# A change to a kernel

A Trainium2 kernel in Tile for eight cores. Each change is traced through the code before it is run; then its result is given, and at the end why.

## The inputs

From the reference program:

~~~python
D_MODEL = 2048
BATCH = 1
SEQ = 256
DEPTH = 2
GRID_W = 64
CTX_LEN = 256
EXPAND = 2
D_INNER = EXPAND * D_MODEL
A_WIDTH = D_INNER // 2
H_A = 8
DV_A = A_WIDTH // H_A
DK_A = DV_A // 2
QK_WIDTH = H_A * DK_A
B_WIDTH = D_INNER - A_WIDTH
G_B = 8
GB_DIM = B_WIDTH // G_B
EVEN_IN = 2 * QK_WIDTH + 2 * A_WIDTH + 2 * B_WIDTH
C_WIDTH = D_INNER
ODD_IN = 4 * C_WIDTH
CONV_W = 3
CHUNK = 128
ROPE_BASE = 10000.0
EPS = 1e-6
N_EVEN = (DEPTH + 1) // 2
N_ODD = DEPTH // 2
kernel_name = "hybrid_retnet_fnet_shortconv_prefix_dit"
_drawn_inputs = setup_float32
def setup_float32(seed: int = 0) -> dict:
    key = jax.random.key(0)
    ks = jax.random.split(key, 15)
    def nrm(k, shape, scale):
        return jax.random.normal(k, shape, jnp.float32) * scale
    base = jnp.asarray(np.log(-np.log1p(-2.0 ** (-5.0 - np.arange(H_A)))), jnp.float32)
    return {
        'x': nrm(ks[0], (BATCH, SEQ, D_MODEL), 1.0),
        'c': nrm(ks[1], (BATCH, D_MODEL), 1.0),
        'ctx': nrm(ks[2], (BATCH, CTX_LEN, D_MODEL), 1.0),
        'c_ctx': nrm(ks[3], (D_MODEL,), 1.0),
        'ada_w': nrm(ks[4], (DEPTH, D_MODEL, 3 * D_MODEL), 0.5 * D_MODEL ** -0.5),
        'ada_b': nrm(ks[5], (DEPTH, 3 * D_MODEL), 0.02),
        'norm_w': 1.0 + nrm(ks[6], (DEPTH, D_MODEL), 0.02),
        'ev_w_in': nrm(ks[7], (N_EVEN, D_MODEL, EVEN_IN), D_MODEL ** -0.5),
        'ret_decay_logit': base[None, None, :] + nrm(ks[8], (N_EVEN, 2, H_A), 0.1),
        'fno_w': nrm(ks[9], (N_EVEN, G_B, GB_DIM, GB_DIM), GB_DIM ** -0.5),
        'ev_w_out': nrm(ks[10], (N_EVEN, D_INNER, D_MODEL), D_INNER ** -0.5),
        'od_w_in': nrm(ks[11], (N_ODD, D_MODEL, ODD_IN), D_MODEL ** -0.5),
        'conv_w': nrm(ks[12], (N_ODD, CONV_W, C_WIDTH), CONV_W ** -0.5),
        'od_w_out': nrm(ks[13], (N_ODD, C_WIDTH, D_MODEL), C_WIDTH ** -0.5),
        'final_norm_w': 1.0 + nrm(ks[14], (D_MODEL,), 0.02),
    }
def setup_float32(seed=0):
    import zlib
    import numpy as np
    out = dict(_drawn_inputs(seed))
    spreads = {}
    factors = {'norm_w': 4.967, 'final_norm_w': 2.785}
    for name, (base, spread) in spreads.items():
        noise = np.random.default_rng([zlib.crc32(name.encode()), seed]).standard_normal(out[name].shape)
        drawn = base * np.exp(spread * noise) if base else spread * noise
        out[name] = __import__('jax').numpy.asarray(drawn.astype(out[name].dtype))
    for name, factor in factors.items():
        out[name] = (out[name] * factor).astype(out[name].dtype)
    return out
def setup_inputs():
    return {k: jnp.asarray(v).astype(jnp.bfloat16) for k, v in setup_float32(0).items()}
~~~

## The kernel

This version passes the check below.

~~~python
import numpy as np
import ml_dtypes
import concourse.bass as bass
import concourse.tile as tile
from concourse import mybir
BF = mybir.dt.bfloat16
F32 = mybir.dt.float32
I32 = mybir.dt.int32
ACTF = mybir.ActivationFunctionType
ALU = mybir.AluOpType
AX = ("core_a", "core_b", "hbm")
GROUPS = [list(range(8))]
EPS = 1e-6
WARM = 5
WARM2 = 1
DEPTH = 4
D = 2048
NC = 16
SYNC = mybir.DependencyInfo(mybir.DependencyClass.Sync, mybir.DependencyReason.DATA)
def input_shard_spec():
    return {
        "norm_w": (None, AX),
        "ret_decay_logit": (None, None, AX),
        "fno_w": (None, AX, None, None),
        "conv_w": (None, None, AX),
        "od_w_out": (None, AX, None),
    }
def _consts():
    p = np.arange(128)
    cols = {}
    out = []
    pos = 0
    def add(name, a):
        nonlocal pos
        a = np.asarray(a, np.float32).reshape(128, -1)
        cols[name] = (pos, pos + a.shape[1])
        pos += a.shape[1]
        out.append(a)
    t = np.arange(256)
    inv = 10000.0 ** (-np.arange(32) / 32.0)
    ang = np.concatenate([(t // 64)[:, None] * inv, (t % 64)[:, None] * inv], -1).T
    j = np.arange(2)[None, :] * 128 + p[:, None]
    w = 2 * np.pi * (j[:, :, None] * t[None, None, :] % 256) / 256.0
    add("fh", np.stack([np.cos(w), np.sin(w)], 2)[:, :, :, 0:129])
    add("cos", np.concatenate([np.cos(ang), np.cos(ang)], 0))
    add("sin", np.concatenate([-np.sin(ang), np.sin(ang)], 0))
    return np.concatenate(out, 1).astype(ml_dtypes.bfloat16), cols
def kernel(tc, ins, outs):
    nc = tc.nc
    carr, ccol = _consts()
    cdram = nc.inline_tensor(carr, name="kconst")
    ET = mybir.EngineType
    with tc.sbuf_pool(name="sb", bufs=1) as sb, tc.psum_pool(name="ps", bufs=4) as pp, tc.manual_schedule(
        engines={ET.PE, ET.DVE, ET.Activation, ET.SP, ET.Pool}
    ):
        _body(tc, nc, ins, outs[0], sb, pp, cdram, ccol)
def _body(tc, nc, ins, out, sb, pp, cdram, ccol):
    def T(shape, dt, name, **kw):
        return sb.tile(shape, dt, name=name, **kw)
    def PS(shape=(128, 512), dt=F32):
        return pp.tile(list(shape), dt, name="ps", tag="ps", bufs=4)
    def OP():
        return pp.tile([128, 512], F32, name="op", tag="op", bufs=4)
    def mm(o, lhsT, rhs, start, stop):
        nc.tensor.matmul(o, lhsT, rhs, start=start, stop=stop)
    chain = []
    hold = []
    depths = [6]
    def wl(dst, src):
        depth = depths[0]
        ins_ = nc.sync.dma_start(out=dst, in_=src)
        while hold:
            tc.add_manual_dep(ins_.ins, hold.pop().ins.name, SYNC, reason="exchange first")
        if len(chain) >= depth:
            tc.add_manual_dep(ins_.ins, chain[-depth].ins.name, SYNC, reason="bounded queue")
        chain.append(ins_)
    def load_cols(dst, w, c0, n, pieces=4, mid=None):
        s = w[:, bass.ds(pid * n + c0, n)].rearrange("(k p) n -> p k n", p=128)
        st = NC // pieces
        for i in range(pieces):
            wl(dst[:, i * st : (i + 1) * st, :], s[:, i * st : (i + 1) * st, :])
            if mid and i == 0:
                mid()
    def rms(ss, nm, w=1):
        t = T([128, w], F32, nm)
        u = T([128, w], F32, nm + "e")
        nc.vector.tensor_scalar(u[:], ss, EPS, None, ALU.add)
        nc.gpsimd.tensor_tensor(t[:], u[:], mhalf[:, 0:w], ALU.pow)
        return t
    mhalf = T([128, 2], F32, "mhalf")
    nc.vector.memset(mhalf[:], -0.5)
    wzt = T([128, 3, 512], BF, "wzt", tag="cwr")
    wz = wzt[:, 0, :]
    nc.vector.memset(wz, 0.0)
    epst = T([128, 1], F32, "epst")
    nc.vector.memset(epst[:], EPS)
    holder = {}
    def gather(sem, dst, src, pattern, sizes=None):
        cc = holder["cc"]
        inc = cc.remote_dma_broadcast_einops(dst, src, remote_sem=cc.sems[sem], repeat=pattern, sizes=sizes)
        cc.wait_inc(cc.sems[sem], inc, acquire=[dst])
    def a2a(sem, dst, src, pattern="R (S i) f -> S (R i) f"):
        cc = holder["cc"]
        inc = cc.remote_dma_broadcast_einops(dst, src, remote_sem=cc.sems[sem], rearrange=pattern)
        cc.wait_inc(cc.sems[sem], inc, acquire=[dst])
    mod0 = T([128, 8, 8], F32, "mod0")
    mod1 = T([128, 8, 4], F32, "mod1")
    g0t = T([128, 8, 256], BF, "g0t", tag="gt")
    fnw = T([128, 256], BF, "fnw")
    xall = T([128, 8, NC, 32], BF, "xall", tag="c")
    call = T([128, 8, NC, 32], BF, "call", tag="b")
    rx0 = [T([128, D], BF, f"rx0{h}", tag=f"rx{h}") for h in range(2)]
    h1all = [T([128, 8, NC, 16], BF, f"h1all{h}") for h in range(2)]
    block1 = tc.collective(
        replica_groups=GROUPS, sems=14,
        shared_outs=[
            mod0[:], call[:], g0t[:], mod1[:], fnw[:], rx0[0][:, 0:1024], rx0[0][:, 1024:2048],
            rx0[1][:], *(h1all[h][:, :, 8 * g : 8 * g + 8, :] for h in range(2) for g in range(2)), xall[:, :, 0:8, :], xall[:, :, 8:16, :],
        ],
    )
    holder["cc"] = block1.__enter__()
    brow = T([128, 256], BF, "brow")
    nc.gpsimd.memset(brow[:], 0.0)
    cst = T([128, ccol["sin"][1]], BF, "cst")
    def C(name):
        a, b = ccol[name]
        return cst[:, a:b]
    stage = T([32, 128], BF, "stage")
    stageb = T([16, 128], BF, "stageb")
    xs = T([128, 512], BF, "xs")
    cs0 = T([128, 512], BF, "cs0")
    lgraw = T([128, 2], BF, "lgraw")
    fno = T([128, 2, 256], BF, "fno")
    def shard(name):
        return ins[name][0, bass.ds(pid * 32, 32), :].rearrange("t (g f) -> (t g) f", g=4)
    nc.scalar.dma_start(out=cst[:], in_=cdram[:, :])
    nc.scalar.dma_start(out=fno[:], in_=ins["fno_w"][0, 0].rearrange("(k p) n -> p k n", p=128))
    nc.scalar.dma_start(out=stage[0:16, :], in_=ins["c"][0, :].rearrange("(k p) -> k p", p=128))
    nc.scalar.dma_start(out=stage[16:32, :], in_=ins["c_ctx"][:].rearrange("(k p) -> k p", p=128))
    pid = nc.sync.partition_id()
    def load_xs():
        for h in range(2):
            nc.sync.dma_start(
                out=xs[64 * h : 64 * h + 64, :],
                in_=ins["x"][0, bass.ds(pid * 16 + 128 * h, 16), :].rearrange("t (g f) -> (t g) f", g=4),
            )
    adaw = {}
    def load_bias():
        adab = ins["ada_b"][:, :].rearrange("l (s n) -> (l s) n", s=3)[:, bass.ds(pid * 256, 256)]
        nc.sync.dma_start(out=stageb[0:12, :], in_=adab.rearrange("a (j p) -> a j p", p=128))
        nc.sync.dma_start(out=stageb[12:16, :], in_=ins["norm_w"][:, :].rearrange("l (j p) -> (l j) p", p=128))
    def load_ada(l, s, mid=None, pieces=4):
        adaw[l, s] = T([128, NC, 256], BF, f"ada{l}{s}", tag="ada", bufs=3)
        load_cols(adaw[l, s][:], ins["ada_w"][l], s * D, 256, pieces, mid)
    load_ada(0, 1, load_xs, 2)
    nc.scalar.dma_start(out=lgraw[:], in_=ins["ret_decay_logit"][0, :, 0].partition_broadcast(128))
    load_ada(0, 0, None, 2)
    load_bias()
    win = T([128, NC, 1280], BF, "win", tag="win")
    wi = ins["ev_w_in"][0]
    wu = wi[:, bass.ds(pid * 256 + 6144, 256)].rearrange("(k p) n -> p k n", p=128)
    for i in range(2):
        wl(win[:, 4 * i : 4 * i + 4, 384:640], wu[:, 4 * i : 4 * i + 4, :])
    depths[0] = DEPTH
    def loads2():
        for i in range(2, 4):
            wl(win[:, 4 * i : 4 * i + 4, 384:640], wu[:, 4 * i : 4 * i + 4, :])
        def load_ctx():
            nc.sync.dma_start(out=cs0[:], in_=shard("ctx"))
            nc.sync.dma_start(out=fnr[:], in_=ins["final_norm_w"][bass.ds(pid * 256, 256)].partition_broadcast(16))
        load_cols(win[:, :, 128:384], wi, 2048, 256, mid=load_ctx)
        load_cols(win[:, :, 1024:1280], wi, 8192, 256)
        load_cols(win[:, :, 0:128], wi, 1024, 128, 2)
        load_cols(win[:, :, 640:768], wi, 0, 128, 2)
        load_ada(0, 2)
        load_cols(win[:, :, 768:1024], wi, 4096, 256)
        for k in (2, 3, 0, 1):
            for g in range(2):
                wl(
                    wo0[:, k, g * 1024 : g * 1024 + 1024],
                    ins["ev_w_out"][0][
                        bass.ds(pid * 256 + (k // 2) * 2048 + (k % 2) * 128, 128), g * 1024 : g * 1024 + 1024
                    ],
                )
        nc.sync.dma_start(out=brow[0:1, :], in_=ins["ada_b"][1:2, bass.ds(pid * 256 + 2 * D, 256)])
    fnr = T([16, 256], BF, "fnr")
    wo0 = T([128, 4, D], BF, "wo0", tag="wo")
    identf = T([128, 128], F32, "identf")
    nc.gpsimd.memset(identf[:], 1.0)
    nc.gpsimd.affine_select(
        out=identf[:], in_=identf[:], pattern=[[-1, 128]], compare_op=ALU.is_equal, fill=0.0, base=0,
        channel_multiplier=1,
    )
    blk4 = T([128, 128], F32, "blk4")
    nc.gpsimd.memset(blk4[:], 1.0)
    b4 = blk4[:].rearrange("p (a b) -> p a b", b=4)
    for base, cm, st in ((0, 1, -4), (3, -1, 4)):
        nc.gpsimd.affine_select(
            out=b4, in_=b4, pattern=[[st, 32], [0, 4]], compare_op=ALU.is_ge, fill=0.0, base=base,
            channel_multiplier=cm,
        )
    identb = T([128, 128], BF, "identb")
    nc.vector.tensor_copy(identb[:], identf[:])
    ident = identb[:]
    lnk = T([128, 1], F32, "lnk")
    nc.vector.memset(lnk[:], float(-0.5 * np.log(128.0)))
    rel = T([128, 2, 256], F32, "rel", tag="t2a")
    nc.gpsimd.iota(
        rel[:], [[-128, 2], [1, 256]], base=0, channel_multiplier=-1, allow_small_or_imprecise_dtypes=True
    )
    tio = T([128, 256], F32, "tio", tag="t1a")
    nc.gpsimd.iota(tio[:], [[1, 256]], base=1, channel_multiplier=0, allow_small_or_imprecise_dtypes=True)
    jio = T([128, 2], F32, "jio")
    nc.gpsimd.iota(jio[:], [[128, 2]], base=0, channel_multiplier=1, allow_small_or_imprecise_dtypes=True)
    perm = T([128, 128], BF, "perm")
    prv = T([128, 128], BF, "prv")
    nxt = T([128, 128], BF, "nxt")
    band = T([128, 240], BF, "band")
    blkf = T([128, 128], F32, "blkf")
    nc.vector.memset(prv[:], 0.0)
    nc.vector.memset(nxt[:], 0.0)
    nc.vector.memset(band[:], 0.0)
    id2 = identb[:].rearrange("p (b m) -> p b m", b=2)
    nc.gpsimd.tensor_copy(prv[:].rearrange("p (b m) -> p b m", b=2)[:, :, 1:64], id2[:, :, 0:63])
    nc.gpsimd.tensor_copy(nxt[:].rearrange("p (b m) -> p b m", b=2)[:, :, 0:63], id2[:, :, 1:64])
    nc.gpsimd.tensor_copy(perm[:, 0:64], identb[:, 64:128])
    nc.gpsimd.tensor_copy(perm[:, 64:128], identb[:, 0:64])
    b16 = T([128, 16], F32, "b16")
    nc.vector.tensor_reduce(
        b16[:], identf[:].rearrange("p (g j) -> p j g", j=16), axis=mybir.AxisListType.X, op=ALU.add
    )
    nc.vector.tensor_copy(band[:, 112:128], b16[:])
    nc.vector.tensor_copy(blkf[:].rearrange("p (g j) -> p g j", j=16), b16[:].unsqueeze(1).to_broadcast([128, 8, 16]))
    jio2 = T([128, 2], F32, "jio2")
    nc.vector.tensor_scalar(jio2[:], jio[:], -1.0, 255.0, ALU.mult, ALU.add)
    tio2 = T([128, 256], F32, "tio2", tag="t1b")
    nc.vector.tensor_scalar(tio2[:], tio[:], -1.0, 257.0, ALU.mult, ALU.add)
    relf = rel[:].rearrange("p a b -> p (a b)")
    rneg = T([128, 512], F32, "rneg", tag="t2b")
    nc.vector.tensor_scalar(rneg[:], relf, -1.0, 0.0, ALU.mult, ALU.max)
    warm_act = T([128, 1], F32, "warm_act")
    nc.scalar.activation(warm_act[:], lnk[:], ACTF.Tanh)
    lg = T([128, 2], F32, "lg")
    nc.scalar.activation(lg[:], lgraw[:], ACTF.Exp)
    nc.vector.tensor_scalar(lg[:], lg[:], -1.0, None, ALU.mult)
    RD = float(D) ** -0.5
    def shard_norm(src, dst, nm):
        ss = T([128, 1], F32, nm + "ss")
        sq = T([128, 512], BF, nm + "sq", tag="sq512")
        nc.scalar.activation(sq[:], src[:], ACTF.Square, scale=RD, accum_out=ss[:])
        ps = PS()
        mm(ps[:, 0:1], blk4[:], ss[:], True, True)
        r = rms(ps[:, 0:1], nm + "r")
        nc.vector.tensor_scalar(dst[:], src[:], r[:], None, ALU.mult)
    def shard_T(src, nm):
        pt = PS((128, 512), BF)
        for j in range(4):
            nc.tensor.transpose(pt[:, j * 128 : j * 128 + 128], src[:, j * 128 : j * 128 + 128], ident)
        t = T([128, NC, 32], BF, nm + "T")
        o = t[:].rearrange("p (g j) t -> p j t g", j=4)
        i = pt[:].rearrange("p (j t g) -> p j t g", j=4, g=4)
        nc.vector.tensor_copy(o[:, 0:2], i[:, 0:2])
        nc.scalar.copy(o[:, 2:4], i[:, 2:4])
        return t
    def shard_send(t, dst, sem, c0, c1):
        gather(
            sem, dst[:, :, c0:c1, :].rearrange("p r c t -> p r (c t)"),
            t[:, c0:c1, :].rearrange("p c t -> p (c t)"), "R P F -> S P R F",
        )
    def dummies(n, cols=512):
        w = PS()
        for _ in range(n):
            mm(w[:, 0:cols], wz[:, 0:128], wz[:, 0:cols], True, True)
    dummies(12)
    xn = T([128, 512], BF, "xn")
    shard_norm(xs, xn, "x")
    fh = C("fh").rearrange("p (k s c) -> p k s c", k=2, s=2)
    frev = T([128, 2, 2, 128], BF, "frev", tag="d")
    nc.vector.tensor_copy(frev[:, :, 0, :], fh[:, :, 0, 128:0:-1])
    nc.vector.tensor_scalar(frev[:, :, 1, :], fh[:, :, 1, 128:0:-1], -1.0, None, ALU.mult)
    G = T([128, 2, 2, 256], BF, "G")
    def g_mat(ct, mid=None):
        ps = PS()
        for half in range(2):
            for k in range(2):
                mm(
                    ps[:, half * 256 : half * 256 + 256],
                    frev[:, k, half, :] if ct else fh[:, k, half, 0:128], fno[:, k, :], k == 0, k == 1,
                )
            if mid and half == 0:
                mid()
        nc.scalar.mul(G[:, ct, 0, :], ps[:, 0:256], 1.0 / 256)
        nc.scalar.mul(G[:, ct, 1, :], ps[:, 256:512], -1.0 / 256)
    pst = PS((128, 32), BF)
    nc.tensor.transpose(pst[:, :], stage[:, :], ident[0:32, 0:32])
    dummies(5)
    scT = T([128, NC, 2], BF, "scT")
    vecs = T([128, 16], F32, "vecs")
    scf = T([128, NC], F32, "scf")
    chalf = T([128, 32], F32, "chalf")
    cth = T([128, 32], F32, "cth")
    nc.scalar.activation(cth[:], pst[:, 0:32], ACTF.Tanh, scale=0.5)
    nc.vector.tensor_scalar(chalf[:], pst[:, 0:32], 0.5, None, ALU.mult)
    nc.vector.scalar_tensor_tensor(
        scT[:].rearrange("p k s -> p s k"), cth[:].rearrange("p (s k) -> p s k", s=2), 1.0,
        chalf[:].rearrange("p (s k) -> p s k", s=2), ALU.add, ALU.mult,
    )
    nc.vector.scalar_tensor_tensor(scf[:], cth[:, 0:NC], 1.0, chalf[:, 0:NC], ALU.add, ALU.mult)
    zfb = T([128, 2, 2], F32, "zfb")
    xif = T([128, 2, 256], F32, "xif", tag="t2d")
    dmat = T([128, 512], F32, "dmat", tag="t2c")
    nc.scalar.activation(zfb[:, 0, :], jio2[:], ACTF.Exp, scale=lg[:, 0:1], bias=lnk[:])
    nc.scalar.activation(zfb[:, 1, :], jio[:], ACTF.Exp, scale=lg[:, 1:2], bias=lnk[:])
    nc.scalar.activation(xif[:, 0, :], tio[:], ACTF.Exp, scale=lg[:, 0:1])
    nc.scalar.activation(xif[:, 1, :], tio2[:], ACTF.Exp, scale=lg[:, 1:2])
    xT = shard_T(xn, "x")
    shard_send(xT, xall, 11, 0, 8)
    ps0 = [OP() for _ in range(4)]
    pack0 = T([128, 2, 4], F32, "pack0")
    def gemv0(s, j, lo, hi):
        o = ps0[2 * s + j][:, 0:2]
        for k in range(lo, hi):
            mm(o, adaw[0, s][:, k, j * 128 : j * 128 + 128], scT[:, k, :], k == 0, k == NC - 1)
    for lo in (0, 8):
        for j in range(2):
            gemv0(1, j, lo, lo + 8)
    nc.vector.tensor_scalar(relf, relf, 0.0, lg[:, 0:1], ALU.max, ALU.mult)
    nc.vector.scalar_tensor_tensor(relf, rneg[:], lg[:, 1:2], relf, ALU.mult, ALU.add)
    nc.scalar.activation(dmat[:], relf, ACTF.Exp, bias=lnk[:])
    nc.scalar.activation(warm_act[:], lnk[:], ACTF.Silu)
    for j in range(2):
        gemv0(0, j, 0, 8)
    def vec_T():
        dummies(2)
        pstb = PS((128, 16), BF)
        nc.tensor.transpose(pstb[:, :], stageb[:, :], ident[0:16, 0:16])
        nc.vector.tensor_copy(vecs[:], pstb[:])
    g_mat(0, vec_T)
    dummies(2)
    for j in range(2):
        a = pack0[:, j, 0:2]
        nc.vector.tensor_scalar(a, ps0[2 + j][:, 0:2], 1.0, vecs[:, 2 + j : 3 + j], ALU.add, ALU.add)
        nc.vector.tensor_scalar(a, a, vecs[:, 12 + j : 13 + j], None, ALU.mult)
    for j in range(2):
        gemv0(0, j, 8, NC)
    for j in range(2):
        nc.vector.tensor_scalar(pack0[:, j, 2:4], ps0[j][:, 0:2], vecs[:, j : j + 1], None, ALU.add)
    if True:
        gather(0, mod0[:], pack0[:].rearrange("p a b -> p (a b)"), "R P F -> S P R F")
        hold.append(holder["cc"].last_trigger)
        loads2()
        m0 = mod0[:].rearrange("p r (j v) -> p (r j) v", j=2)
        shard_send(xT, xall, 12, 8, 16)
        own = T([128, 4, 128], BF, "own")
        nc.gpsimd.memset(own[:], 0.0)
        for h in range(2):
            for e in range(2):
                v = own[:, 2 * h + e, :].rearrange("p (g e i) -> p g e i", g=4, e=2)[:, :, e, :]
                nc.gpsimd.memset(v, 1.0)
                nc.gpsimd.affine_select(
                    out=v, in_=v, pattern=[[-1, 4], [-4, 16]], compare_op=ALU.is_equal, fill=0.0, base=-64 * h,
                    channel_multiplier=1,
                )
        g_mat(1)
        dummies(WARM)
        cwr = T([128, 3, 512], BF, "cwr", tag="cwr")
        nc.sync.dma_start(out=cwr[0:1, :, :], in_=ins["conv_w"][:, :, :])
        def modulate(dst, src, v, act):
            for c in range(NC):
                if c in act:
                    nc.scalar.activation(
                        dst(c), src(c), ACTF.Identity, scale=m0[:, c, v : v + 1], bias=m0[:, c, 2 + v : 3 + v],
                    )
                else:
                    nc.vector.tensor_scalar(
                        dst(c), src(c), m0[:, c, v : v + 1], m0[:, c, 2 + v : 3 + v], ALU.mult, ALU.add
                    )
        hx = T([128, NC, 256], BF, "hx", tag="a")
        modulate(
            lambda c: hx[:, c, :].rearrange("p (h r i) -> p r h i", h=2, r=8),
            lambda c: xall[:, :, c, :].rearrange("p r (h i) -> p r h i", h=2), 0, (1, 4, 7, 10, 13),
        )
        vu = T([128, 2, 512], BF, "vu")
        def proj_tok(col, mid=None, at=6):
            ps = [OP(), OP()]
            for k in range(NC):
                if k == at and mid:
                    mid()
                for tt in range(2):
                    mm(
                        ps[tt][:, 0:256], hx[:, k, tt * 128 : tt * 128 + 128], win[:, k, col : col + 256],
                        k == 0, k == NC - 1,
                    )
            return ps
        raw = {}
        def proj_kq(name, col):
            ps = PS()
            for k in range(NC):
                mm(ps[:, 0:256], win[:, k, col : col + 128], hx[:, k, :], k == 0, k == NC - 1)
            raw[name] = T([128, 256], BF, name + "raw")
            nc.scalar.copy(raw[name][:], ps[:, 0:256])
        psu = proj_tok(384)
        for tt in range(2):
            nc.scalar.copy(vu[:, tt, 256:512], psu[tt][:, 0:256])
        psv = proj_tok(128, lambda: shard_norm(cs0, cs0, "c"), 13)
        for tt in range(2):
            nc.scalar.copy(vu[:, tt, 0:256], psv[tt][:, 0:256])
        cwf = cwr[:].rearrange("p w n -> p (w n)")
        nc.gpsimd.partition_broadcast(cwf, cwf[0:1, :])
        A = T([128, 2, 2, 256], BF, "A")
        for ct in range(2):
            ps = PS()
            for tt in range(2):
                mm(
                    ps[:, 0:258].rearrange("p (s c) -> p s c", s=2),
                    vu[:, tt, 256 + ct * 128 : 256 + ct * 128 + 128], fh[:, tt], tt == 0, tt == 1,
                )
            pv = ps[:, 0:258].rearrange("p (s c) -> p s c", s=2)
            nc.scalar.copy(A[:, ct, :, 0:129], pv)
            nc.vector.tensor_copy(A[:, ct, 0, 129:256], pv[:, 0, 127:0:-1])
            nc.vector.tensor_scalar(A[:, ct, 1, 129:256], pv[:, 1, 127:0:-1], -1.0, None, ALU.mult)
        psg = proj_tok(1024, lambda: shard_send(shard_T(cs0, "c"), call, 1, 0, NC), 4)
        sgf = T([128, 512], BF, "sgf")
        for tt in range(2):
            nc.scalar.activation(sgf[:, tt * 256 : tt * 256 + 256], psg[tt][:, 0:256], ACTF.Silu)
        pof = PS()
        for tt in range(2):
            n = 0
            for ct in range(2):
                for half in range(2):
                    mm(
                        pof[:, tt * 256 : tt * 256 + 256],
                        A[:, ct, half, tt * 128 : tt * 128 + 128], G[:, ct, half, :], n == 0, n == 3,
                    )
                    n += 1
        yf = T([128, 512], BF, "yf")
        nc.vector.tensor_tensor(yf[:], pof[:], sgf[:], ALU.mult)
        proj_kq("k", 0)
        hc = T([128, NC, 256], BF, "hc", tag="d")
        modulate(
            lambda c: hc[:, c, :].rearrange("p (r t) -> p r t", r=8), lambda c: call[:, :, c, :], 1, (1, 4, 7, 10, 13)
        )
        proj_kq("q", 640)
        pt = PS((128, 512), BF)
        for k in range(4):
            nc.tensor.transpose(pt[:, k * 128 : k * 128 + 128], yf[:, k * 128 : k * 128 + 128], ident)
        ytf = T([128, 4, 128], BF, "ytf")
        nc.scalar.copy(ytf[:].rearrange("p a b -> p (a b)"), pt[:])
        rot = {}
        pr = {}
        qs = T([128, 2, 256], BF, "qs")
        def rope():
            for name in ("k", "q"):
                pr[name] = PS()
                mm(pr[name][:, 0:256], perm[:], raw[name][:], True, True)
            for name in ("k", "q"):
                t1 = T([128, 256], F32, name + "t1", tag="t1a")
                nc.vector.tensor_tensor(t1[:], raw[name][:], C("cos"), ALU.mult)
                t2 = T([128, 256], F32, name + "t2", tag="t1b")
                nc.vector.tensor_tensor(t2[:], pr[name][:, 0:256], C("sin"), ALU.mult)
                rot[name] = T([128, 256], BF, name + "r")
                nc.vector.tensor_tensor(rot[name][:], t1[:], t2[:], ALU.add)
            for d in range(2):
                nc.vector.tensor_tensor(qs[:, d, :], rot["q"][:], xif[:, d, :], ALU.mult)
        def ada_col(ps, key, j, n):
            for k in range(NC):
                mm(
                    ps[:, n : n + 1], adaw[key][:, k, j * 128 : j * 128 + 128], scT[:, k, 0:1], k == 0, k == NC - 1
                )
        onesb = T([128, 128], BF, "onesb")
        nc.gpsimd.memset(onesb[:], 1.0)
        kcs = T([128, 2, 2, 128], BF, "kcs")
        vc = T([128, 2, 256], BF, "vc")
        sd = T([128, 2, 256], BF, "sd")
        psk = [OP(), OP()]
        for k in range(NC):
            for tt in range(2):
                mm(psk[tt][:, 0:384], hc[:, k, tt * 128 : tt * 128 + 128], win[:, k, 0:384], k == 0, k == NC - 1)
            if k == 5:
                rope()
            if k == 11:
                psa = PS((128, 8))
            if k in (12, 14):
                ada_col(psa, (0, 2), k // 2 - 6, k // 2 - 6)
            if k == 15:
                col0 = T([128, 2], BF, "col0")
                nc.vector.tensor_tensor(col0[:], psa[:, 0:2], vecs[:, 4:6], ALU.add)
                psc = PS()
                for jt in range(2):
                    mm(
                        psc[:, jt * 256 : jt * 256 + 256], rot["k"][:, jt * 128 : jt * 128 + 128], rot["q"][:], True, True
                    )
                nc.vector.tensor_tensor(sd[:].rearrange("p a b -> p (a b)"), psc[:], dmat[:], ALU.mult)
        for tt in range(2):
            for d in range(2):
                nc.vector.tensor_scalar(kcs[:, tt, d, :], psk[tt][:, 0:128], zfb[:, d, tt : tt + 1], None, ALU.mult)
            nc.scalar.copy(vc[:, tt, :], psk[tt][:, 128:384])
        def gate(tt, lo, hi, ps):
            for k in range(lo, hi):
                mm(
                    ps[:, 0:256], hx[:, k, tt * 128 : tt * 128 + 128], win[:, k, 768:1024], k == 0, k == NC - 1
                )
        yc, rso, por = {}, {}, {}
        oss = T([128, 2], F32, "oss")
        sqo = T([128, 256], BF, "sqo")
        def outputs(tt):
            s = slice(tt * 128, tt * 128 + 128)
            por[tt] = PS()
            for jt in range(2):
                mm(por[tt][:, 0:256], sd[:, jt, s], vu[:, jt, 0:256], jt == 0, False)
            for d in range(2):
                mm(por[tt][:, 0:256], qs[:, d, s], st[:, d, :], False, d == 1)
            nc.scalar.activation(
                sqo[:], por[tt][:, 0:256], ACTF.Square, scale=1.0 / 16, accum_out=oss[:, tt : tt + 1]
            )
            rso[tt] = rms(oss[:, tt : tt + 1], f"rso{tt}")
        sgr = {}
        def gate_silu(tt, ps):
            sgr[tt] = T([128, 256], BF, "sgr", tag=f"sgr{tt}")
            nc.scalar.activation(sgr[tt][:], ps[:, 0:256], ACTF.Silu)
        def gate_out(tt):
            yc[tt] = T([128, 256], BF, "ycr", tag=f"ycr{tt}")
            nc.vector.scalar_tensor_tensor(yc[tt][:], por[tt][:, 0:256], rso[tt][:], sgr[tt][:], ALU.mult, ALU.mult)
        def y_T(y, tag, n=4):
            pt = PS((128, n * 128), BF)
            for k in range(n):
                nc.tensor.transpose(pt[:, k * 128 : k * 128 + 128], y[:, k * 128 : k * 128 + 128], ident)
            yt = T([128, n, 128], BF, "yt", tag=tag)
            nc.vector.tensor_copy(yt[:].rearrange("p a b -> p (a b)"), pt[:])
            return yt
        def evac(part, c0, n, ps, gate_):
            return nc.vector.tensor_tensor(
                part[:, c0 : c0 + n], ps[:, 0:n],
                gate_[:, c0 // 256 : (c0 + n) // 256, :].rearrange("p a b -> p (a b)"), ALU.mult,
            )
        def outproj(yt, w, part, gate_, qs_, split=1):
            n = 512 // split
            for c0 in [q * 512 + i * n for q in qs_ for i in range(split)]:
                ps = OP()
                for k in range(4):
                    mm(ps[:, 0:n], yt[:, k, :], w(k)[:, c0 : c0 + n], k == 0, k == 3)
                evac(part, c0, n, ps, gate_)
        def outproj_f(tt, qs_):
            for q in qs_:
                op[tt, q] = OP()
                for k in range(2):
                    mm(op[tt, q][:], ytf[:, 2 * tt + k, :], wo0[:, 2 + k, q * 512 : q * 512 + 512], k == 0, False)
        def outproj_r(yt, part, tt, qs_):
            for q in qs_:
                for k in range(2):
                    mm(op[tt, q][:], yt[:, k, :], wo0[:, k, q * 512 : q * 512 + 512], False, k == 1)
                e = evac(part, q * 512, 512, op[tt, q], g0t)
            return e
        op = {}
        pga = [PS()]
        gate(0, 0, 12, pga[0])
        psr = PS()
        for v in range(2):
            mm(psr[:, v * 128 : v * 128 + 128], col0[:, v : v + 1].to_broadcast([128, 128]), ident, True, True)
        pack0g = T([128, 256], BF, "pack0g")
        nc.scalar.copy(pack0g[:], psr[:, 0:256])
        gather(2, g0t[:], pack0g[:], "R p f -> S p R f")
        gather(13, fnw[:], fnr[:], "R p f -> S (R p) f")
        gate(0, 12, NC, pga[0])
        st = T([128, 2, 256], BF, "st")
        psS = PS()
        for d in range(2):
            for tt in range(2):
                mm(psS[:, d * 256 : d * 256 + 256], kcs[:, tt, d, :], vc[:, tt, :], tt == 0, tt == 1)
        nc.scalar.copy(st[:].rearrange("p a b -> p (a b)"), psS[:])
        gate_silu(0, pga[0])
        pga.append(PS())
        gate(1, 0, 6, pga[1])
        outputs(0)
        gate_out(0)
        outproj_f(0, range(4))
        gate(1, 6, 8, pga[1])
        def sel(q):
            return band[:, 112 - 16 * q : 240 - 16 * q]
        def total(r, base, ps=None, qs_=range(8), last=7):
            if ps is None:
                ps = PS()
                for n, (a, b) in enumerate(base):
                    mm(ps[:, 0:256], a, b, n == 0, False)
            for q in qs_:
                mm(ps[:, 0:256], sel(q), r[:, q * 256 : q * 256 + 256], False, q == last)
            return ps
        def mean_sq(x, nm):
            s2 = T([128, 1], F32, "s2" + nm)
            sq = T([128, 256], BF, "sq" + nm, tag="sq", bufs=2)
            nc.scalar.activation(sq[:], x, ACTF.Square, scale=RD, accum_out=s2[:])
            return s2
        def token_rms(s2, nm):
            ps = PS()
            mm(ps[:, 0:1], blkf[:], s2[:], True, True)
            t = T([128, 1], F32, "tr" + nm)
            u = T([128, 1], F32, "tre" + nm)
            nc.vector.tensor_scalar(u[:], ps[:, 0:1], EPS, None, ALU.add)
            nc.gpsimd.tensor_tensor(t[:], u[:], mhalf[:, 0:1], ALU.pow)
            return t
        def token_rms_act(s2, nm):
            ps = PS()
            mm(ps[:, 0:1], blkf[:], s2[:], True, True)
            t = T([128, 1], F32, "tr" + nm)
            nc.scalar.activation(t[:], ps[:, 0:1], ACTF.Abs_reciprocal_sqrt, bias=epst[:])
            return t
        yt0 = y_T(yc[0], "ytr0", 2)
        gate(1, 8, 10, pga[1])
        part = [T([128, D], BF, f"part0{h}", tag="bd"[h]) for h in range(2)]
        early = outproj_r(yt0, part[0], 0, (0, 1))
        a2a(4, rx0[0][:, 0:1024], part[0][:, 0:1024])
        outproj_r(yt0, part[0], 0, (2, 3))
        a2a(5, rx0[0][:, 1024:2048], part[0][:, 1024:2048])
        gate(1, 10, NC, pga[1])
        gate_silu(1, pga[1])
        outputs(1)
        gate_out(1)
        load_ada(1, 1)
        load_ada(1, 0)
        hold.append(early)
        odc = T([128, NC, 512], BF, "odc", tag="odc")
        odw = ins["od_w_in"][0]
        cgs = odw[:, bass.ds(pid * 512 + 4096, 512)].rearrange("(k p) n -> p k n", p=128)
        def load_cg(lo, hi):
            for i in range(lo, hi):
                wl(odc[:, 2 * i : 2 * i + 2, :], cgs[:, 2 * i : 2 * i + 2, :])
        load_cg(0, 6)
        odx = T([128, NC * 1280], BF, "odx", tag="win")
        odB = odx[:, 0 : NC * 1024].rearrange("p (k n) -> p k n", k=NC)
        zwb = odx[:, NC * 1024 :].rearrange("p (h w n) -> p h w n", h=2, w=4)
        xts = odw[:, bass.ds(pid * 512 + 8192, 512)].rearrange("(k p) n -> p k n", p=128)
        def load_xt(lo, hi):
            for i in range(lo, hi):
                wl(odB[:, 2 * i : 2 * i + 2, 512:1024], xts[:, 2 * i : 2 * i + 2, :])
        x1hl = {}
        def send_n1(r1, psy, h):
            n1 = T([128, 256], BF, f"n1{h}")
            nc.scalar.activation(n1[:], psy[:, 0:256], ACTF.Copy, scale=r1[:])
            return n1
        def send_n1T(n1, psy, h):
            pt = PS((128, 256), BF)
            for f in range(2):
                nc.tensor.transpose(pt[:, f * 128 : f * 128 + 128], n1[:, f * 128 : f * 128 + 128], ident)
            n1T = T([128, NC, 16], BF, f"n1T{h}")
            o = n1T[:].rearrange("p (q f) i -> p f q i", f=2)
            i = pt[:].rearrange("p (f q i) -> p f q i", f=2, q=8)
            for g in range(2):
                cp = nc.scalar.copy(o[:, :, 4 * g : 4 * g + 4, :], i[:, :, 4 * g : 4 * g + 4, :])
                gather(
                    7 + 2 * h + g, h1all[h][:, :, 8 * g : 8 * g + 8, :].rearrange("p r c i -> p r (c i)"),
                    n1T[:, 8 * g : 8 * g + 8, :].rearrange("p c i -> p (c i)"), "R P F -> S P R F",
                )
            return cp
        def x1_hi(psy, h):
            hi = T([128, 256], BF, f"x1hi{h}")
            nc.scalar.copy(hi[:], psy[:, 0:256])
            return hi
        def x1_lo(psy, hi, h):
            lo = T([128, 256], BF, f"x1lo{h}")
            nc.vector.tensor_tensor(lo[:], psy[:, 0:256], hi[:], ALU.subtract)
            x1hl[h] = ((ident, hi[:]), (ident, lo[:]))
        def mine(h):
            return [(own[:, 2 * h + e, :], xs[:, e * 256 : e * 256 + 256]) for e in range(2)]
        psa = PS((128, 8))
        for j in range(2):
            ada_col(psa, (1, 1), j, j)
        outproj_f(1, (0, 1))
        psy = total(rx0[0], mine(0), None, range(4))
        outproj_f(1, (2,))
        total(rx0[0], None, psy, range(4, 8))
        s2 = mean_sq(psy[:, 0:256], "a0")
        hi = x1_hi(psy, 0)
        ada_col(psa, (1, 0), 0, 2)
        yt1 = y_T(yc[1], "ytr1", 2)
        r1 = token_rms(s2, "a0")
        x1_lo(psy, hi, 0)
        ada_col(psa, (1, 0), 1, 3)
        pack1 = T([128, 4], F32, "pack1")
        nc.vector.scalar_tensor_tensor(pack1[:, 0:2], psa[:, 0:2], 1.0, vecs[:, 8:10], ALU.add, ALU.add)
        nc.vector.tensor_tensor(pack1[:, 2:4], psa[:, 2:4], vecs[:, 6:8], ALU.add)
        nc.vector.tensor_tensor(pack1[:, 0:2], pack1[:, 0:2], vecs[:, 14:16], ALU.mult)
        gather(3, mod1[:], pack1[:], "R p f -> S p R f")
        n1 = send_n1(r1, psy, 0)
        outproj_f(1, (3,))
        outproj_r(yt1, part[1], 1, (0,))
        hold.append(send_n1T(n1, psy, 0))
        outproj_r(yt1, part[1], 1, (1,))
        outproj_r(yt1, part[1], 1, (2, 3))
        a2a(6, rx0[1][:], part[1][:])
        load_cg(6, 8)
        load_xt(0, 8)
        h1c = [T([128, NC, 128], BF, f"h1c{h}", tag="ac"[h]) for h in range(2)]
        def modulate1(h, acts):
            for c in range(NC):
                o = h1c[h][:, c, :].rearrange("p (r i) -> p r i", r=8)
                i = h1all[h][:, :, c, :]
                a = mod1[:, c // 2, c % 2 : c % 2 + 1]
                b = mod1[:, c // 2, 2 + c % 2 : 3 + c % 2]
                if c in acts:
                    nc.scalar.activation(o, i, ACTF.Identity, scale=a, bias=b)
                else:
                    nc.vector.tensor_scalar(o, i, a, b, ALU.mult, ALU.add)
        def proj1(w, col, h, lo=0, hi=NC, ps=None, n=512):
            ps = ps or PS()
            for k in range(lo, hi):
                mm(ps[:, 0:n], h1c[h][:, k, :], w[:, k, col : col + n], k == 0, k == NC - 1)
            return ps
        cg, z, zw, cs, y1, s1 = {}, {}, {}, {}, {}, {}
        def cg_out(h, ps):
            cg[h] = T([128, 512], BF, "cg", tag=("sd", "yf")[h])
            nc.scalar.copy(cg[h][:], ps[:])
        def z_out(h, ps):
            z[h] = T([128, 512], BF, "z", tag=("xT", "cT")[h])
            nc.vector.tensor_tensor(z[h][:], ps[:], cg[h][:], ALU.mult)
            zw[h] = zwb[:, h, :, :]
            for w in range(3):
                nc.vector.tensor_tensor(zw[h][:, w, :], z[h][:], cwr[:, w, :], ALU.mult)
        warm2 = OP()
        for _ in range(WARM2):
            mm(warm2[:], ident, xs[:], True, True)
        modulate1(0, (0, 3, 6, 10, 13))
        cg_out(0, proj1(odc, 0, 0))
        psy = total(rx0[1], mine(1))
        s2 = mean_sq(psy[:, 0:256], "a1")
        hi = x1_hi(psy, 1)
        ps = proj1(odB, 512, 0, 0, 3)
        r1 = token_rms(s2, "a1")
        x1_lo(psy, hi, 1)
        n1 = send_n1(r1, psy, 1)
        proj1(odB, 512, 0, 3, 9, ps)
        hold.append(send_n1T(n1, psy, 1))
        load_cols(odB[:, :, 0:512], odw, 12288, 512, 8)
        load_ada(1, 2)
        proj1(odB, 512, 0, 9, NC, ps)
        modulate1(1, (1, 4, 7, 10, 13))
        z_out(0, ps)
        accs = [T([128, 256], F32, "acc", tag=t) for t in ("cs0", "sgf")]
        for k in range(NC):
            a = accs[k % 2]
            w = adaw[1, 2][:, k, :]
            if k == 1:
                nc.vector.tensor_scalar(a[:], w, scf[:, 1:2], None, ALU.mult)
            else:
                nc.vector.scalar_tensor_tensor(
                    a[:], w, scf[:, k : k + 1], a[:] if k else brow[:], ALU.mult, ALU.add
                )
        acc1 = accs[0]
        nc.vector.tensor_tensor(acc1[:], accs[0][:], accs[1][:], ALU.add)
        acc_hl = [T([128, 256], BF, "acc" + n, tag=n + "raw") for n in "kq"]
        nc.vector.tensor_copy(acc_hl[0][:], acc1[:])
        nc.vector.tensor_tensor(acc_hl[1][:], acc1[:], acc_hl[0][:], ALU.subtract)
        cg_out(1, proj1(odc, 0, 1))
    block1.__exit__(None, None, None)
    g1t = T([128, 8, 256], BF, "g1t", tag="gt")
    rx1 = [T([128, D], BF, f"rx1{h}", tag=f"rx{h}") for h in range(2)]
    oall = T([128, 2, 8, 256], BF, "oall", tag="odc")
    rall = T([128, 8], F32, "rall")
    odb = T([128, NC, 512], BF, "odb", tag="wo")
    load_cols(odb[:], odw, 0, 512, 8)
    wo1 = [T([128, 2, D], BF, f"wo1{k}", tag="ada", bufs=3) for k in range(2)]
    for g in range(2):
        for k in range(4):
            wl(
                wo1[k // 2][:, k % 2, g * 1024 : g * 1024 + 1024],
                ins["od_w_out"][0, 128 * k : 128 * k + 128, g * 1024 : g * 1024 + 1024],
            )
    with tc.collective(
        replica_groups=GROUPS, sems=10,
        shared_outs=[
            g1t[:], rx1[0][:], rx1[1][:, 0:1024], rx1[1][:, 1024:1536], rx1[1][:, 1536:2048], oall[:, 0, :, :],
            oall[:, 1, 0:4, :], oall[:, 1, 4:6, :], oall[:, 1, 6:8, :], rall[:],
        ],
    ) as cc:
        holder["cc"] = cc
        z_out(1, proj1(odB, 512, 1))
        def g_out(h, ps):
            s1[h] = T([128, 512], BF, "s1", tag=("t1a", "t1b")[h])
            nc.scalar.activation(s1[h][:], ps[:], ACTF.Silu)
        def conv(h):
            pc = PS()
            mm(pc[:], prv[:], zw[h][:, 0, :], True, False)
            mm(pc[:], nxt[:], zw[h][:, 2, :], False, True)
            cs[h] = T([128, 512], F32, "cs", tag=("t2c", "t2d")[h])
            nc.vector.tensor_tensor(cs[h][:], pc[:], zw[h][:, 1, :], ALU.add)
            nc.vector.tensor_tensor(cs[h][:], cs[h][:], s1[h][:], ALU.mult)
        def y_mul(h, ps):
            y1[h] = T([128, 512], BF, "y1", tag=("t2a", "t2b")[h])
            nc.vector.tensor_tensor(y1[h][:], ps[:], cs[h][:], ALU.mult)
        def w1(k):
            return wo1[k // 2][:, k % 2, :]
        def finish_rms(h, psz):
            s2 = mean_sq(psz[:, 0:256], f"b{h}")
            return s2
        def finish_norm(h, psz, s2):
            zf = T([128, 256], F32, f"zf{h}", tag=("qs", "st")[h])
            nc.vector.tensor_tensor(zf[:], psz[:, 0:256], fnw[:], ALU.mult)
            r2 = token_rms_act(s2, f"b{h}")
            o2 = T([128, 256], BF, f"o2{h}")
            nc.vector.tensor_scalar(o2[:], zf[:], r2[:], None, ALU.mult)
            return o2
        def finish_send(sem, h, o2, q0, q1):
            gather(
                sem, oall[:, h, q0:q1, :], o2[16 * q0 : 16 * q1, :], "R (q i) f -> S (R i) q f",
                {"q": q1 - q0, "i": 16},
            )
        def store(eng, h, q0, q1):
            return eng.dma_start(
                out=out[0, 128 * h : 128 * h + 128, 256 * q0 : 256 * q1],
                in_=oall[:, h, q0:q1, :].rearrange("p q f -> p (q f)"),
            )
        g_out(0, proj1(odB, 0, 0))
        conv(0)
        pg1 = proj1(odB, 0, 1, 0, 8)
        psr = PS()
        for n, a in enumerate(acc_hl):
            mm(psr[:, 0:256], onesb[:], a[:], n == 0, n == 1)
        pack2 = T([128, 256], BF, "pack2")
        nc.scalar.copy(pack2[:], psr[:, 0:256])
        gather(0, g1t[:], pack2[:], "R p f -> S p R f")
        ps = proj1(odb, 0, 0)
        y_mul(0, ps)
        proj1(odB, 0, 1, 8, 13, pg1)
        yt0 = y_T(y1[0], "kcs")
        proj1(odB, 0, 1, 13, NC, pg1)
        g_out(1, pg1)
        nc.scalar.activation(warm_act[:], epst[:], ACTF.Abs_reciprocal_sqrt)
        parts = [T([128, D], BF, f"part1{h}", tag="bd"[h]) for h in range(2)]
        outproj(yt0, w1, parts[0], g1t, range(4))
        a2a(1, rx1[0][:], parts[0][:])
        conv(1)
        y1[1] = T([128, 512], BF, "y1", tag="t2b")
        yt1 = T([128, 4, 128], BF, "yt", tag="vc")
        def y_half(g, ps):
            f = slice(256 * g, 256 * g + 256)
            nc.vector.tensor_tensor(y1[1][:, f], ps[:, 0:256], cs[1][:, f], ALU.mult)
        def y_half_T(g):
            pt = PS((128, 256), BF)
            for k in range(2):
                c = 256 * g + 128 * k
                nc.tensor.transpose(pt[:, k * 128 : k * 128 + 128], y1[1][:, c : c + 128], ident)
            nc.vector.tensor_copy(yt1[:, 2 * g : 2 * g + 2, :].rearrange("p a b -> p (a b)"), pt[:])
        y_half(0, proj1(odb, 0, 1, n=256))
        psz0 = total(rx1[0], x1hl[0])
        s20 = finish_rms(0, psz0)
        ps = proj1(odb, 256, 1, 0, 8, n=256)
        y_half_T(0)
        o20 = finish_norm(0, psz0, s20)
        finish_send(5, 0, o20, 0, 8)
        proj1(odb, 256, 1, 8, NC, ps, 256)
        y_half(1, ps)
        pieces = ((0, 4), (4, 6), (6, 8))
        psz = [total(rx1[1], x1hl[1], None, ()) for _ in pieces]
        y_half_T(1)
        outproj(yt1, w1, parts[1], g1t, (0, 1))
        a2a(2, rx1[1][:, 0:1024], parts[1][:, 0:1024])
        outproj(yt1, w1, parts[1], g1t, (2,))
        a2a(3, rx1[1][:, 1024:1536], parts[1][:, 1024:1536])
        outproj(yt1, w1, parts[1], g1t, (3,), 2)
        a2a(4, rx1[1][:, 1536:2048], parts[1][:, 1536:2048])
        store(nc.sync, 0, 0, 4)
        zu = T([128, 256], BF, "zu")
        s21 = T([128, 1], F32, "s2b1")
        sq1 = T([128, 256], BF, "sqb1", tag="sq", bufs=2)
        for n, (q0, q1) in enumerate(pieces):
            total(rx1[1], None, psz[n], range(q0, q1), q1 - 1)
            r = slice(16 * q0, 16 * q1)
            nc.scalar.activation(sq1[r, :], psz[n][r, 0:256], ACTF.Square, scale=RD, accum_out=s21[r, :])
            nc.vector.tensor_tensor(zu[r, :], psz[n][r, 0:256], fnw[r, :], ALU.mult)
            finish_send(6 + n, 1, zu, q0, q1)
        ps = PS()
        mm(ps[:, 0:1], blkf[:], s21[:], True, True)
        r1 = T([16, 8], F32, "r1")
        nc.scalar.activation(
            r1[:], ps[0:16, 0:1].to_broadcast([16, 8]), ACTF.Abs_reciprocal_sqrt, bias=epst[0:16, :]
        )
        gather(9, rall[:], r1[:], "R i f -> S (R i) f")
        st0 = store(nc.sync, 0, 4, 8)
        tc.add_manual_dep(st0.ins, holder["cc"].last_trigger.ins.name, SYNC, reason="exchange first")
        for j in (0, 3, 1, 2):
            o = oall[:, 1, 2 * j : 2 * j + 2, :]
            if j == 3:
                nc.scalar.activation(o, o, ACTF.Copy, scale=rall[:, 0:1])
            else:
                nc.vector.tensor_scalar(o, o, rall[:, 0:1], None, ALU.mult)
            store((nc.sync, nc.scalar)[j == 3], 1, 2 * j, 2 * j + 2)
~~~

## The check

Each version is built for the chip and then run in the instruction-level simulator with its race detector on. The run must end, and the outputs must be finite and agree with the reference within bounds. A version can fail by a data race, a semaphore race, a deadlock, NaN or inf, wrong values, a read of memory that it has not written, or a refusal by the build. The simulator fills memory that was never written with NaN and refuses most reads of bytes that still belong to an earlier tile. Tile gives a tile its slot at its first write; tiles of one tag take their slots in the order in which the code first writes them, while other ready work may be reordered; a deadlock over slots is found when the kernel is built.

## Change 1, to the kernel above

~~~diff
--- before.py
+++ after.py
@@ -89,9 +89,9 @@
         return t
     mhalf = T([128, 2], F32, "mhalf")
     nc.vector.memset(mhalf[:], -0.5)
-    wzt = T([128, 3, 512], BF, "wzt", tag="cwr")
-    wz = wzt[:, 0, :]
-    nc.vector.memset(wz, 0.0)
+    cwr = T([128, 3, 512], BF, "cwr")
+    wz = cwr[:, 0, :]
+    nc.vector.memset(cwr[:], 0.0)
     epst = T([128, 1], F32, "epst")
     nc.vector.memset(epst[:], EPS)
     holder = {}
@@ -363,8 +363,9 @@
                 )
         g_mat(1)
         dummies(WARM)
-        cwr = T([128, 3, 512], BF, "cwr", tag="cwr")
-        nc.sync.dma_start(out=cwr[0:1, :, :], in_=ins["conv_w"][:, :, :])
+        nc.sync.dma_start(
+            out=cwr[:].rearrange("(a b) w n -> a b w n", b=32)[:, 0], in_=ins["conv_w"][0].partition_broadcast(4)
+        )
         def modulate(dst, src, v, act):
             for c in range(NC):
                 if c in act:
@@ -406,7 +407,7 @@
         for tt in range(2):
             nc.scalar.copy(vu[:, tt, 0:256], psv[tt][:, 0:256])
         cwf = cwr[:].rearrange("p w n -> p (w n)")
-        nc.gpsimd.partition_broadcast(cwf, cwf[0:1, :])
+        nc.vector.stream_shuffle(cwf.bitcast(F32), cwf.bitcast(F32), [0] * 32)
         A = T([128, 2, 2, 256], BF, "A")
         for ct in range(2):
             ps = PS()
~~~

### Trace

1. The diff, hunk by hunk.
   - Hunk 1: `wzt` (tag `cwr`) goes. `cwr`, [128, 3, 512] BF, is created at the top under the name `cwr`. `wz` becomes `cwr[:, 0, :]`, and the DVE memset covers all three rows of 512 instead of one.
   - Hunk 2: the second `cwr` tile goes. The SP DMA, which wrote partition 0, now writes partitions 0, 32, 64 and 96, from `conv_w[0]` broadcast four times.
   - Hunk 3: the Pool `partition_broadcast` goes. A DVE `stream_shuffle` works in place on a float32 view of `cwr`, with 32 mask entries of 0.
   - No PSUM tile, collective semaphore or other tag is touched.

2. Space and slots. Before, two tiles of tag `cwr` shared one buffer of 3 * 512 * 2 = 3072 bytes per partition. Now one tile of 3072 bytes takes it. Other tiles without a tag, such as `mhalf`, go through the same helper. The total does not grow. The slot handover from `wzt` to `cwr` is gone, and with it the wait for release, so a write-after-read dependency must take its place (step 4).

3. Names. `cwr` is now bound near the top of `_body`, before every use: `wz` in `dummies`, the DMA, `cwf`, and `cwr[:, w, :]` in `z_out`. `wzt` appears nowhere else in the printed code. `z_out` closes over the same function's `cwr`. This closes.

4. Does the DMA overwrite `wz` while the PE still reads it? Readers of `wz` are the matmuls `mm(w[:, 0:cols], wz[:, 0:128], wz[:, 0:cols], True, True)`.
   - The calls are `dummies(12)`, `dummies(5)`, `dummies(2)` in `vec_T` (run inside `g_mat(0, vec_T)`), `dummies(2)`, and `dummies(WARM)` with 5. The last stands directly before the DMA in program order.
   - No later call exists; `warm2` multiplies `ident` by `xs`.
   - The DMA writes row 0 on four partitions, which the matmuls read, and Tile tracks that write-after-read pair within the one tile. The same tracking orders the DMA after the memset. Results of `dummies` are never read, so zeros matter only for finiteness.

5. DMA shapes.
   - Destination: [128, 3, 512] rearranged with b=32 becomes [4, 32, 3, 512]. Index 0 on the second dimension leaves [4, 3, 512], whose leading dimension steps 32 partitions.
   - The Trainium skill's DMA page warns of a non-leading dimension that steps whole partitions; here only dimension 0 does so, and the later steps 512 and 1 stay inside a partition's row. The SBUF page's rule that dimension 0 steps exactly one row is stated for compute engines, and this is a DMA.
   - Source: `conv_w` is (1, 3, 4096), split over 8 cores on axis 2, thus (1, 3, 512) per core. `[0]` gives [3, 512] and `partition_broadcast(4)` gives [4, 3, 512]. The sides match, both are BF, and a source may repeat.
   - It is issued from SP with no cast. Each destination element is named once: partition 0 gets w0, w1, w2, as do 32, 64 and 96.

6. What the shuffle reads. It covers 128 partitions of 1536 bf16, viewed as 768 float32. Partitions 0, 32, 64 and 96 hold conv weights from the DMA. The other 124 hold zeros because the memset is now over `cwr[:]`; with the old memset of row 0 alone, rows 1 and 2 there would be unwritten. No unwritten byte is read. The DMA-to-DVE read-after-write is a cross-queue dependency that Tile turns into a wait.

7. What the shuffle writes. Does entry 0 mean partition 0 of all 128, or of each 32? With 32 entries and 128 active partitions, each group of 32 takes its own first partition: 0-31 from 0, 32-63 from 32, 64-95 from 64, 96-127 from 96. The Trainium skill describes the reshape block's SHUFFLE as a 32-way permute, and any-quadrant routing as limited to at most 32 active partitions. The four DMA copies are identical, so all 128 partitions end with the core's three rows. This equals what the Pool broadcast of partition 0 gave.

8. Is the in-place form safe? Input and output are the same access pattern. The DVE streams along the free dimension, and column f of the output depends only on column f of the input, read before it is written. The split halves of the 2-port modes, which break shifted overlaps, do not enter: the VectorE page gives STREAM_SHUFFLE only a 1x program, and there is no shift. The source partition writes back its own value.

9. Does the float32 view change bits? Each word holds two bf16 weights, and the upper one supplies sign and exponent. `conv_w` is normal with scale 3^-0.5, so the upper half is an ordinary finite number and the word a finite normal float32. A float32-to-float32 move should leave it alone. A word with a zero upper half and a nonzero lower one would be subnormal; that needs an exact zero draw. The zero words are harmless. Alignment: 1536 is even, and the tile starts on a padded boundary, a multiple of 4. Both operands are SBUF.

10. Can the DVE now hang waiting for the DMA?
    - The DVE reaches the shuffle after `shard_norm(cs0, cs0, "c")` and before the copies into `A`. The DMA stands on SP behind all of `loads2()`, whose loads wait on `chain[-4]`, the first also on the trigger of `gather(0, ...)`.
    - That trigger needs `pack0`, made by earlier DVE instructions. `load_ada(0, 2)` is the third of three `ada` slots, and `wo0`, `win`, `cs0` and `fnr` are first uses. The `brow` load waits for an early Pool memset.
    - Another wait is for `dummies(WARM)`, ahead on the PE; its PSUM slots are freed by earlier PE, DVE and ScalarE work. Nothing ahead of the DMA on SP needs a DVE instruction behind the shuffle, so no cycle exists; the DVE may only stall.

11. Neighbours. The preceding DVE work is on `cs0` and `cn`-type statistics, the following on `A`; neither overlaps `cwr`. The shuffle has one SBUF input starting at partition 0, so the two-input quadrant hang cannot start with it. On Pool, removing the broadcast removes a wait on the `cwr` DMA. The next send, of `call`, still waits for `shard_T(cs0, "c")`, whose DVE copy is behind the shuffle. The later readers in `z_out` are DVE multiplies that Tile orders behind the shuffle. Correction: the statistics tiles are named `css` and `cr`; the absence of overlap stands.

12. Weighing. No race, cycle, unwritten byte or wrong value was found. The riskiest new access is the in-place shuffle over all 128 partitions, closed by `nc.vector.memset(cwr[:], 0.0)` together with the four DMA copies at steps of 32. The residual risk is a builder refusal of the bitcast or the strided-partition destination, which no printed line supports. The forecast is a pass.

Verdict before the run: it passes the check (chance of passing: 85 in 100).

### Result

The version passed the check.

## Why change 1 passed

A near version read memory that it had not written, or went out of bounds:

~~~text
concourse.bass_interp.WorkerFailure: Worker process crashed during simulation: 1 (exit code 1), 2 (exit code 1), 3 (exit code 1), 5 (exit code 1), 6 (exit code 1), 7 (exit code 1), 8 (exit code 1)
Worker 1 raised RuntimeError: Attempt to read data for sbuf tensor cwr_414 (id: 69) accessed memory that's potentially conflicting with
- wzt_104 (line 59, id: 7)
(The other workers' errors are in this exception's `raised`, and on stderr.)
~~~

From that version to this one:

~~~diff
--- before.py
+++ after.py
@@ -90,7 +90,7 @@
     mhalf = T([128, 2], F32, "mhalf")
     nc.vector.memset(mhalf[:], -0.5)
-    wzt = T([128, 3, 512], BF, "wzt", tag="cwr")
-    wz = wzt[:, 0, :]
-    nc.vector.memset(wzt[:], 0.0)
+    cwr = T([128, 3, 512], BF, "cwr")
+    wz = cwr[:, 0, :]
+    nc.vector.memset(cwr[:], 0.0)
     epst = T([128, 1], F32, "epst")
     nc.vector.memset(epst[:], EPS)
@@ -364,5 +364,4 @@
         g_mat(1)
         dummies(WARM)
-        cwr = T([128, 3, 512], BF, "cwr", tag="cwr")
         nc.sync.dma_start(
             out=cwr[:].rearrange("(a b) w n -> a b w n", b=32)[:, 0], in_=ins["conv_w"][0].partition_broadcast(4)
~~~

The easiest place to break is the in-place `stream_shuffle`. It reads all 128 partitions of `cwr`, while the DMA writes only partitions 0, 32, 64 and 96. The other 124 partitions must therefore already hold bytes written under the same tile.

`nc.vector.memset(cwr[:], 0.0)` supplies them: one tile, all three rows, zeroed before the DMA. The four DMA copies then give each group of 32 its own first partition, so mask `[0] * 32` fills every partition with the weights.

The near version zeroed all of `wzt` and then made a second tile, `cwr = T([128, 3, 512], BF, "cwr", tag="cwr")`, in the same slot. Its DMA wrote four partitions of the new tile; the other 124 still belonged to `wzt`. The message fits this: a read of `cwr_414` touched memory "potentially conflicting with" `wzt_104`. It names neither the partitions nor the reading instruction, but in the code the shuffle is the first read of `cwr`, and it writes all 128 partitions before `z_out` reads them. The rule comes from the check and the message: the simulator refuses most reads of an earlier tile's bytes through a later one, whatever the bytes hold. Merging the two tiles removes that. The old Pool broadcast was protected because it read only `cwf[0:1, :]` and wrote the rest.

The trace in hindsight. The forecast was right. Step 6 decided it, though it credits the full-width memset and compares only with "the old memset of row 0 alone". The near version shows that zeroing every row is not enough under a second tile; the single tile, noted in steps 2 and 3, is equally needed.

Step 11 names "`cn`-type statistics", which do not exist, and its correction, "statistics tiles are named `css` and `cr`", is incomplete: `shard_norm(cs0, cs0, "c")` also makes `cre`, which the DVE writes, and the scratch tile `csq`; none overlaps `cwr`.

Step 7 rested partly on a guess about the 32-entry mask, and step 12 left a builder refusal of the strided destination or the bitcast open. The pass settles these for the build and simulator only; no run on a chip is shown.

To carry over. When a write of a whole tile is replaced by a partial DMA plus an in-place shuffle over all partitions, check that the remaining partitions were written through that same tile, not through an earlier tile in its slot.
